# A block of TensorE matmul measurements appended after the last feed-forward layer, reading its hidden-state tile and the last weight tiles

A Trainium2 kernel in Tile, reviewed for correctness before it was run.

## The reference

~~~python
import math
import jax, jax.numpy as jnp
from jax import lax
import numpy as np
D_MODEL = 1024
BATCH = 1
SEQ = 256
DEPTH = 2
N_A_LAYERS = (DEPTH + 1) // 2
N_B_LAYERS = DEPTH - N_A_LAYERS
HEAD_DIM = 64
MEM_HEADS = 4
MEM_WIDTH = MEM_HEADS * HEAD_DIM
PRIMARY_WIDTH = D_MODEL - MEM_WIDTH
B_HEADS = PRIMARY_WIDTH // HEAD_DIM
CONV_CH = PRIMARY_WIDTH
CONV_WIDTH = 31
D_FF = 256 * ((8 * D_MODEL // 3 + 255) // 256)
MOBA_BLOCK = 256
MOBA_TOPK = 3
Q_CHUNK = 16
ROPE_THETA = 500000.0
ROPE_DIM = HEAD_DIM // 4
EPS = 1e-6
kernel_name = 'conformer_conv_moba_yoco_hybrid'
def rms_norm(x, g):
    xf = x.astype(jnp.float32)
    y = xf * lax.rsqrt(jnp.mean(xf * xf, axis=-1, keepdims=True) + EPS)
    return (y * g.astype(jnp.float32)).astype(x.dtype)
def layer_norm(x, g, b):
    xf = x.astype(jnp.float32)
    xc = xf - jnp.mean(xf, axis=-1, keepdims=True)
    y = xc * lax.rsqrt(jnp.mean(xc * xc, axis=-1, keepdims=True) + EPS)
    return (y * g.astype(jnp.float32) + b.astype(jnp.float32)).astype(x.dtype)
def swiglu(x, w_gate, w_up, w_down):
    return (jax.nn.silu(x @ w_gate) * (x @ w_up)) @ w_down
def partial_rope(x, positions):
    half = ROPE_DIM // 2
    inv_freq = 1.0 / (ROPE_THETA ** (jnp.arange(0, ROPE_DIM, 2, dtype=jnp.float32) / ROPE_DIM))
    ang = positions.astype(jnp.float32)[..., None] * inv_freq
    cos = jnp.cos(ang)[:, :, None, :]
    sin = jnp.sin(ang)[:, :, None, :]
    xr = x[..., :ROPE_DIM].astype(jnp.float32)
    x1, x2 = xr[..., :half], xr[..., half:]
    rot = jnp.concatenate([x1 * cos - x2 * sin, x2 * cos + x1 * sin], axis=-1)
    return jnp.concatenate([rot.astype(x.dtype), x[..., ROPE_DIM:]], axis=-1)
def conformer_conv(u, dw_kernel, dw_bias, ln_g, ln_b):
    a, gate = jnp.split(u, 2, axis=-1)
    h = a * jax.nn.sigmoid(gate)
    h = lax.conv_general_dilated(h, dw_kernel.astype(h.dtype), window_strides=(1,),
                                 padding=[(CONV_WIDTH - 1, 0)],
                                 dimension_numbers=('NWC', 'WIO', 'NWC'),
                                 feature_group_count=CONV_CH) + dw_bias
    return jax.nn.silu(layer_norm(h, ln_g, ln_b))
def memory_attention(q, mem_n, w_mem_kv, q_g, k_g):
    B, S = q.shape[:2]
    M = mem_n.shape[1]
    k, v = jnp.split(mem_n @ w_mem_kv, 2, axis=-1)
    k = rms_norm(k.reshape(B, M, MEM_HEADS, HEAD_DIM), k_g)
    v = v.reshape(B, M, MEM_HEADS, HEAD_DIM)
    q = rms_norm(q.reshape(B, S, MEM_HEADS, HEAD_DIM), q_g)
    logits = jnp.einsum('bshd,bmhd->bhsm', q, k).astype(jnp.float32) * (HEAD_DIM ** -0.5)
    p = jax.nn.softmax(logits, axis=-1).astype(v.dtype)
    return jnp.einsum('bhsm,bmhd->bshd', p, v).reshape(B, S, MEM_WIDTH)
def shared_moba_kv(h, positions, kv_norm_g, w_kv, k_norm_g):
    B, S, _ = h.shape
    k, v = jnp.split(rms_norm(h, kv_norm_g) @ w_kv, 2, axis=-1)
    k = partial_rope(rms_norm(k.reshape(B, S, B_HEADS, HEAD_DIM), k_norm_g), positions)
    v = v.reshape(B, S, B_HEADS, HEAD_DIM)
    n_blocks = -(-S // MOBA_BLOCK)
    pad = n_blocks * MOBA_BLOCK - S
    def to_blocks(t):
        t = jnp.pad(t, ((0, 0), (0, pad), (0, 0), (0, 0)))
        return t.reshape(B, n_blocks, MOBA_BLOCK, B_HEADS, HEAD_DIM).transpose(0, 3, 1, 2, 4)
    k_blocks = to_blocks(k)
    v_blocks = to_blocks(v)
    k_mean = jnp.mean(k_blocks.astype(jnp.float32), axis=3).astype(k_blocks.dtype)
    return k_blocks, v_blocks, k_mean
def moba_attention(q, k_blocks, v_blocks, k_mean):
    B, S, H, Dh = q.shape
    n_blocks = k_blocks.shape[2]
    topk = min(MOBA_TOPK, n_blocks)
    n_chunks = S // Q_CHUNK
    scale = Dh ** -0.5
    q_chunks = q.reshape(B, n_chunks, Q_CHUNK, H, Dh).transpose(1, 0, 3, 2, 4)
    b_idx = jnp.arange(B)[:, None, None, None]
    h_idx = jnp.arange(H)[None, :, None, None]
    def chunk_attend(args):
        q_c, c = args
        start = c * Q_CHUNK
        own = start // MOBA_BLOCK
        gate = jnp.einsum('bhqd,bhnd->bhqn', q_c, k_mean).astype(jnp.float32)
        gate = jnp.where(jnp.arange(n_blocks) < own, gate, -jnp.inf)
        _, sel = lax.top_k(gate, topk)
        valid = jnp.arange(topk) < own
        k_sel = k_blocks[b_idx, h_idx, sel]
        v_sel = v_blocks[b_idx, h_idx, sel]
        k_own = lax.dynamic_index_in_dim(k_blocks, own, axis=2, keepdims=False)
        v_own = lax.dynamic_index_in_dim(v_blocks, own, axis=2, keepdims=False)
        s_sel = jnp.einsum('bhqd,bhqnjd->bhqnj', q_c, k_sel).astype(jnp.float32) * scale
        s_sel = jnp.where(valid[:, None], s_sel, -jnp.inf)
        s_own = jnp.einsum('bhqd,bhjd->bhqj', q_c, k_own).astype(jnp.float32) * scale
        q_pos = start + jnp.arange(Q_CHUNK)
        k_pos = own * MOBA_BLOCK + jnp.arange(MOBA_BLOCK)
        s_own = jnp.where(k_pos[None, :] <= q_pos[:, None], s_own, -jnp.inf)
        logits = jnp.concatenate([s_sel.reshape(B, H, Q_CHUNK, topk * MOBA_BLOCK), s_own], axis=-1)
        p = jax.nn.softmax(logits, axis=-1).astype(v_blocks.dtype)
        p_sel = p[..., :topk * MOBA_BLOCK].reshape(B, H, Q_CHUNK, topk, MOBA_BLOCK)
        p_own = p[..., topk * MOBA_BLOCK:]
        return (jnp.einsum('bhqnj,bhqnjd->bhqd', p_sel, v_sel)
                + jnp.einsum('bhqj,bhjd->bhqd', p_own, v_own))
    out = lax.map(chunk_attend, (q_chunks, jnp.arange(n_chunks)))
    return out.transpose(1, 0, 3, 2, 4).reshape(B, S, H * Dh)
def setup_inputs(seed: int = 0) -> dict:
    key = jax.random.key(seed)
    it = iter(jax.random.split(key, 64))
    def w(shape, fan_in):
        return jax.random.normal(next(it), shape, jnp.float32) * fan_in ** -0.5
    def gain(shape):
        return 1.0 + 0.01 * jax.random.normal(next(it), shape, jnp.float32)
    def bias(shape):
        return 0.01 * jax.random.normal(next(it), shape, jnp.float32)
    x = jax.random.normal(next(it), (BATCH, SEQ, D_MODEL), jnp.float32)
    mem = jax.random.normal(next(it), (BATCH, 256, D_MODEL), jnp.float32)
    offsets = jax.random.randint(next(it), (BATCH, 1), 0, 8192, dtype=jnp.int32)
    positions = (offsets + jnp.arange(SEQ, dtype=jnp.int32)[None, :]).astype(jnp.int32)
    return {
        'x': x, 'mem': mem, 'positions': positions,
        'ffn1_norm_g': gain((DEPTH, D_MODEL)),
        'ffn1_w_gate': w((DEPTH, D_MODEL, D_FF), D_MODEL),
        'ffn1_w_up': w((DEPTH, D_MODEL, D_FF), D_MODEL),
        'ffn1_w_down': w((DEPTH, D_FF, D_MODEL), D_FF),
        'mix_norm_g': gain((DEPTH, D_MODEL)),
        'mem_norm_g': gain((DEPTH, D_MODEL)),
        'w_mem_kv': w((DEPTH, D_MODEL, 2 * MEM_WIDTH), D_MODEL),
        'mem_q_norm_g': gain((DEPTH, HEAD_DIM)),
        'mem_k_norm_g': gain((DEPTH, HEAD_DIM)),
        'w_o': w((DEPTH, PRIMARY_WIDTH + MEM_WIDTH, D_MODEL), PRIMARY_WIDTH + MEM_WIDTH),
        'ffn2_norm_g': gain((DEPTH, D_MODEL)),
        'ffn2_w_gate': w((DEPTH, D_MODEL, D_FF), D_MODEL),
        'ffn2_w_up': w((DEPTH, D_MODEL, D_FF), D_MODEL),
        'ffn2_w_down': w((DEPTH, D_FF, D_MODEL), D_FF),
        'a_w_in': w((N_A_LAYERS, D_MODEL, 2 * CONV_CH + MEM_WIDTH), D_MODEL),
        'a_dw_kernel': w((N_A_LAYERS, CONV_WIDTH, 1, CONV_CH), CONV_WIDTH),
        'a_dw_bias': bias((N_A_LAYERS, CONV_CH)),
        'a_ln_g': gain((N_A_LAYERS, CONV_CH)),
        'a_ln_b': bias((N_A_LAYERS, CONV_CH)),
        'kv_norm_g': gain((D_MODEL,)),
        'w_kv': w((D_MODEL, 2 * PRIMARY_WIDTH), D_MODEL),
        'k_norm_g': gain((HEAD_DIM,)),
        'b_w_in': w((N_B_LAYERS, D_MODEL, PRIMARY_WIDTH + MEM_WIDTH), D_MODEL),
        'b_q_norm_g': gain((N_B_LAYERS, HEAD_DIM)),
    }
def reference(x, mem, positions, ffn1_norm_g, ffn1_w_gate, ffn1_w_up, ffn1_w_down,
              mix_norm_g, mem_norm_g, w_mem_kv, mem_q_norm_g, mem_k_norm_g, w_o,
              ffn2_norm_g, ffn2_w_gate, ffn2_w_up, ffn2_w_down,
              a_w_in, a_dw_kernel, a_dw_bias, a_ln_g, a_ln_b,
              kv_norm_g, w_kv, k_norm_g, b_w_in, b_q_norm_g):
    B, S, _ = x.shape
    h = x
    shared_kv = None
    for layer in range(DEPTH):
        if layer == N_A_LAYERS:
            shared_kv = shared_moba_kv(h, positions, kv_norm_g, w_kv, k_norm_g)
        h = h + 0.5 * swiglu(rms_norm(h, ffn1_norm_g[layer]), ffn1_w_gate[layer],
                             ffn1_w_up[layer], ffn1_w_down[layer])
        hn = rms_norm(h, mix_norm_g[layer])
        if layer < N_A_LAYERS:
            u = hn @ a_w_in[layer]
            primary = conformer_conv(u[..., :2 * CONV_CH], a_dw_kernel[layer], a_dw_bias[layer],
                                     a_ln_g[layer], a_ln_b[layer])
            q_mem = u[..., 2 * CONV_CH:]
        else:
            j = layer - N_A_LAYERS
            u = hn @ b_w_in[j]
            q = rms_norm(u[..., :PRIMARY_WIDTH].reshape(B, S, B_HEADS, HEAD_DIM), b_q_norm_g[j])
            k_blocks, v_blocks, k_mean = shared_kv
            primary = moba_attention(partial_rope(q, positions), k_blocks, v_blocks, k_mean)
            q_mem = u[..., PRIMARY_WIDTH:]
        mem_out = memory_attention(q_mem, rms_norm(mem, mem_norm_g[layer]), w_mem_kv[layer],
                                   mem_q_norm_g[layer], mem_k_norm_g[layer])
        h = h + jnp.concatenate([primary, mem_out], axis=-1) @ w_o[layer]
        h = h + 0.5 * swiglu(rms_norm(h, ffn2_norm_g[layer]), ffn2_w_gate[layer],
                             ffn2_w_up[layer], ffn2_w_down[layer])
    return h
_drawn_inputs = setup_inputs
def setup_inputs(seed=0):
    import zlib
    import numpy as np
    out = dict(_drawn_inputs(seed))
    spreads = {}
    factors = {'ffn1_norm_g': 8.0,
     'mix_norm_g': 8.0,
     'mem_norm_g': 8.0,
     'mem_q_norm_g': 8.0,
     'mem_k_norm_g': 8.0,
     'ffn2_norm_g': 8.0,
     'a_dw_bias': 35.936,
     'a_ln_g': 64.0,
     'a_ln_b': 64.0,
     'kv_norm_g': 34.272,
     'k_norm_g': 35.813,
     'b_q_norm_g': 38.359}
    for name, (base, spread) in spreads.items():
        noise = np.random.default_rng([zlib.crc32(name.encode()), seed]).standard_normal(out[name].shape)
        drawn = base * np.exp(spread * noise) if base else spread * noise
        out[name] = __import__('jax').numpy.asarray(drawn.astype(out[name].dtype))
    for name, factor in factors.items():
        out[name] = (out[name] * factor).astype(out[name].dtype)
    return out
~~~

## The kernel before

This version passed the check below.

Parts that the change does not touch are left out, as marked.

~~~python
from contextlib import ExitStack
import numpy as np
import concourse.bass as bass
import concourse.tile as tile
from concourse import mybir
from concourse._compat import with_exitstack
F32 = mybir.dt.float32
F32R = mybir.dt.float32r
BF16 = mybir.dt.bfloat16
I32 = mybir.dt.int32
AF = mybir.ActivationFunctionType
ALU = mybir.AluOpType
AX = mybir.AxisListType
P = 128
DM = 1024
KD = DM // P
SEQ = 256
NT = SEQ // P
DFF = 2816
KF = DFF // P
HD = 64
MEM_HEADS = 4
MW = MEM_HEADS * HD
PW = DM - MW
BH = PW // HD
NPAIR = BH // 2
CC = PW // P
TAPS = 31
PAD = TAPS - 1
ROT = 16
HALF = ROT // 2
EPS = 1e-6
SCALE = HD ** -0.5
CH = 2048
HC = 1024
NB = 2 * MW
WARM = 13
MASKED = 1e30
GROUP = 512
REST = PW - GROUP
FREQS = P // 2
BLOCK = P - PAD
BLOCKS = (SEQ + BLOCK - 1) // BLOCK
WINDOWS = ((0, 0), (0, 1), (1, 1), (1, 2))
D_SPEC = 0
D_FWD = HC
D_INV = D_FWD + len(WINDOWS) * P
ND = D_INV + BLOCK
TERMS = 3 * 32
MEM_AT = 9
WIDE = HC + 64
TOKEN_AT = {**dict.fromkeys((*range(9, 11), *range(36, 44), *range(81, 87), *range(120, 124)), 40),
# ... lines 53 to 69 left out
AHEAD = 3
EARLY = 3
X_PIECES = [slice(0, 1), slice(1, 2), slice(2, 3), slice(3, 4), slice(4, 6), slice(6, 8)]
QUARTERS = [slice(i * CH // 4, (i + 1) * CH // 4) for i in range(4)]
HALVES = [slice(0, HC), slice(HC, CH)]
W_PIECES = [[slice(0, CH // 8), slice(CH // 8, CH // 4), *QUARTERS[1:]], HALVES, HALVES]
def x_columns(tiles):
    return slice(KD + tiles.start * SEQ if tiles.start else 0, KD + tiles.stop * SEQ)
ON_POOL = (("a1", 1), ("a3", 0), ("a3", 1), ("a4", 0), ("a4", 1), ("m0", 0))
ON_VECTOR = (("a0", 0), ("a1", 0), ("a3", 1), ("a4", 0), ("a5", 1), ("m0", 1))
OUT_KS = (6, 7, 0, 1, 2, 3, 4, 5)
INV_FREQ = [float.fromhex(h) for h in (
    "0x1.0000000000000p+0", "0x1.8d27600000000p-3", "0x1.3411900000000p-5", "0x1.ddee9e0000000p-8",
    "0x1.72ba420000000p-10", "0x1.1f91f00000000p-12", "0x1.be21880000000p-15", "0x1.5a0f4e0000000p-17")]
TWO_PI = 6.283185307179586
# ... lines 85 to 87 left out
ROUND = 12582912.0
V_FFN1, V_MIX, V_MEM, V_FFN2, V_KV = 0, 16, 32, 48, 64
V_CB = 72
V_LG = V_CB + CC
V_LB = V_LG + CC
V_QG = V_LB + CC
NV = V_QG + 2
G_MQ, G_MK, G_K, G_Q = 0, 1, 3, 4
NG = 5
C_ID, C_MASK, C_FREQ = 0, P, 2 * P
NCONST = 2 * P + HALF
@with_exitstack
def tile_kernel(ctx: ExitStack, tc: tile.TileContext, w, xT, memT, pos, vec, hg, const, spec, out):
    nc = tc.nc
    cp = ctx.enter_context(tc.tile_pool(name="cp", bufs=1))
    wp = ctx.enter_context(tc.tile_pool(name="wp", bufs=3))
    yp = ctx.enter_context(tc.tile_pool(name="yp", bufs=2))
    tp = ctx.enter_context(tc.tile_pool(name="tp", bufs=2))
    ps = ctx.enter_context(tc.tile_pool(name="ps", bufs=2, space=bass.MemoryType.PSUM))
    pads = []
    def apart(pool, size):
        pads.append(pool.tile([P, size // 4], F32, name=f"pad{len(pads)}", bufs=1))
    cst = cp.tile([P, NCONST], F32, name="cst")
    vt = cp.tile([P, NV], F32, name="vt")
    gt = cp.tile([P, NG * HD], F32, name="gt")
    pt = cp.tile([P, NT], I32, name="pt")
    xg = cp.tile([P, KD + KD * SEQ], F32, name="x")
# ... lines 115 to 117 left out
    mT = cp.tile([P, KD, SEQ], F32, name="mT", tag="t8k")
    ident = cst[:, C_ID:C_ID + P]
    busy = cp.tile([P, P], BF16, name="busy")
    nc.vector.memset(busy, 1.0)
    pw = ps.tile([P, 512], F32, name="pw", tag="sc", bufs=2)
    for i in range(WARM):
        nc.tensor.matmul(pw[:, :2 * P], busy, busy[:, None, :].to_broadcast([P, 2, P]), start=True, stop=True)
    onec = cp.tile([P, 1], F32, name="onec")
    nc.vector.memset(onec, 1.0 / DM)
    warm = cp.tile([P, 1], F32, name="warm")
    state = {"chunk": 0, "half": 0, "raw": None, "order": "", "last": {}, "between": None, "made": [], "opens": None}
    raws = [wp.tile([P, CH], F32, name=f"raw{n}", tag="raw", bufs=3) for n in range(2)]
    q = HC // 2
    def piece(src, cols):
        flat = src.rearrange("p c -> (p c)")
        return flat[P * cols.start:P * cols.stop].rearrange("(p c) -> p c", p=P)
    def behind(i, other):
        tc.add_manual_dep(i.ins, other.ins.name,
                          mybir.DependencyInfo(mybir.DependencyClass.NoSync, mybir.DependencyReason.DATA),
                          reason="issue order")
    def load_x(tiles, queue=nc.sync):
        own = x_columns(tiles)
        return queue.dma_start(xg[:, own], piece(xT, own))
    load_x(X_PIECES[0])
    late_x = list(X_PIECES[2:])
# ... lines 143 to 149 left out
    onel = cp.tile([P, 1], F32, name="onel")
    nc.vector.memset(onel, 1.0 / PW)
    onem = cp.tile([P, P], F32, name="onem")
    nc.vector.memset(onem, 1.0 / PW)
    mhalf = cp.tile([P, 16], F32, name="mhalf")
    nc.vector.memset(mhalf, -0.5)
    class Ordered:
        def __init__(self, engine, key):
            self.engine, self.key = engine, key
        def __getattr__(self, name):
            f = getattr(self.engine, name)
            def call(*a, **k):
                i = f(*a, **k)
                return in_order(self.key, i) if self.key in state["order"] else i
            return call
    dve, act, gps = Ordered(nc.vector, "V"), Ordered(nc.scalar, "A"), Ordered(nc.gpsimd, "G")
# ... lines 166 to 169 left out
    def in_order(engine, i):
        last = state["last"].get(engine)
        if engine in state["order"] and last is not None and last is not i:
            behind(i, last)
        state["last"][engine] = i
        return i
    def tables(func):
        behind(nc.scalar.activation(warm, onec, func), state["func"])
    def mmul(*a, **k):
        return in_order("P", nc.tensor.matmul(*a, **k))
    def transp(*a, **k):
        i = in_order("P", nc.tensor.transpose(*a, **k))
        if state["between"] is not None:
            behind(i, state["between"])
            state["between"] = i
    def load_chunk(n):
        if n < 2:
            return raws[n]
        raw = wp.tile([P, CH], F32, name=f"raw{n}", tag="raw", bufs=3)
        if n < len(W_PIECES):
            for cols in W_PIECES[n]:
                state["sync"] = nc.sync.dma_start(raw[:, cols], piece(w[n], cols))
        else:
            state["sync"] = nc.sync.dma_start(raw, w[n])
        return raw
    def half_hi():
        n, h = state["chunk"], state["half"]
        if h == 0:
            state["raw"] = load_chunk(n)
        raw = state["raw"][:, h * HC:(h + 1) * HC]
        at = slice(TOKEN_AT.get(n, 0), TOKEN_AT.get(n, 0) + HC)
        wh = wp.tile([P, WIDE], F32R, name=f"wh{n}_{h}", tag="wh", bufs=4)[:, at]
        wl = wp.tile([P, WIDE], F32R, name=f"wl{n}_{h}", tag="wl", bufs=4)[:, at]
        state["chunk"], state["half"] = (n, 1) if h == 0 else (n + 1, 0)
        q = HC // 2 if n < 2 else HC
        parts = [slice(c, c + q) for c in range(0, HC, q)]
        def hi(s):
            state["act"] = act.activation(wh[:, s], raw[:, s], AF.Copy)
            return state["act"]
        def lo(s):
            state["dve"] = dve.tensor_tensor(wl[:, s], raw[:, s], wh[:, s].bitcast(F32), op=ALU.subtract)
            if state["opens"] is not None:
                behind(state["dve"], state["opens"])
                state["opens"] = None
            return state["dve"]
        return wh, wl, parts, hi, lo
    def make(n):
        for _ in range(n):
            wh, wl, parts, hi, lo = half_hi()
            for s in parts:
                hi(s)
                lo(s)
            state["made"].append((wh, wl))
    def half_chunk():
        if not state["made"]:
            make(1)
        return state["made"].pop(0)
    def tiles_of(n_half):
        for n in range(n_half):
            wh, wl = half_chunk()
            for i in range(8):
                yield wh[:, i * P:(i + 1) * P], wl[:, i * P:(i + 1) * P]
    def mm3(o, wt, y, k, first, last, **kw):
        h, l = wt
        i = mmul(o, h, y[:, k, 0], start=first, stop=False, **kw)
        mmul(o, h, y[:, k, 1], start=False, stop=False, **kw)
        mmul(o, l, y[:, k, 0], start=False, stop=last, **kw)
        return i
    def mm2(o, wt, y, k, first, last, turn=None):
        h, l = wt
        a = mmul(o, h, y[:, k].rearrange("p a s -> p (a s)"), start=first, stop=False)
        if turn is not None:
            state["between"] = a
            turn()
            last_turn, state["between"] = state["between"], None
        b = mmul(o[:, :SEQ], l, y[:, k, 0], start=False, stop=last)
        if turn is not None:
            behind(b, last_turn)
    def mm_group2(o, y, turns):
        for k, wt in enumerate(tiles_of(1)):
            mm2(o, wt, y, k, k == 0, k == KD - 1, turns.get(k))
    def both_halves(name, o, tag):
        c = tp.tile([P, SEQ], F32, name=name + "c", tag="cvq")
        act.activation(c, o[:, SEQ:], AF.Copy)
        a = tp.tile([P, SEQ], F32, name=name, tag=tag)
        dve.tensor_tensor(a, o[:, :SEQ], c, op=ALU.add)
        return a
    def mm3_tok(o, wh, wl, y, t, k, c, first, last):
        s = slice(t * P, (t + 1) * P)
        mmul(o, y[:, k, 0, s], wh[:, c], start=first, stop=False)
        mmul(o, y[:, k, 0, s], wl[:, c], start=False, stop=False)
        mmul(o, y[:, k, 1, s], wh[:, c], start=False, stop=last)
    def psum(name, tag="mm", bufs=4):
        return ps.tile([P, 512], F32, name=name, tag=tag, bufs=bufs)
    def y_tiles(name):
        return yp.tile([P, KD, 2, SEQ], F32R, name=name, tag="y")
# ... lines 266 to 274 left out
    def square_sum(name, acc, src, first, adder=gps):
        if first:
            act.activation(acc, src, AF.Square)
        else:
            sq = tp.tile([P, SEQ], F32, name=name, tag="sq")
            act.activation(sq, src, AF.Square)
            adder.tensor_tensor(acc, acc, sq, op=ALU.add)
    def mean_cols(name, acc):
        pr = psum(name + "p", "aux", 2)
        for i in range(NT):
            mmul(pr[:, i:i + 1], acc[:, i * P:(i + 1) * P], onec, start=True, stop=True)
        v = tp.tile([P, NT], F32, name=name + "v", tag="rv")
        state["stat"] = dve.tensor_scalar(v, pr[:, :NT], EPS, None, op0=ALU.add)
        return v
    def rstd_cols(name, acc):
        v = mean_cols(name, acc)
        r = tp.tile([P, NT], F32, name=name, tag="rc", bufs=3)
        gps.tensor_tensor(r, v, mhalf[:, :NT], op=ALU.pow)
        return r
    def query_eps(name, v):
        e = cp.tile([P, NT], F32, name=name, tag="qe")
        dve.tensor_scalar(e, v, HD * EPS, None, op0=ALU.mult)
        return e
    def bcast_rows(name, r):
        pb = psum(name + "p", "aux", 2)
        for i in range(NT):
            transp(pb[:, i * P:(i + 1) * P], r[:, i:i + 1].to_broadcast([P, P]), ident)
        state["rows"] = state["last"]["P"]
        rb = tp.tile([P, SEQ], F32, name=name, tag="rb")
        dve.tensor_copy(rb, pb[:, :SEQ])
        return rb
    def new_acc(name):
        return tp.tile([P, SEQ], F32, name=name, tag="acc")
    def ffn(name, y, acc, nexts, store=False, quick=False, hook=None, after=None, hook_down=None, r=None, plan=None,
            early=None, turns=()):
        plan = plan or {}
        rows_at = [j for (j, _, _), what in plan.items() if what == "rows"]
        first = acc is None
        if first:
            apart(cp, 32)
        hs = cp.tile([P, KF, 2, SEQ], F32R, name=name + "hs", tag="hs")
        rb = None if r is None else bcast_rows(name + "nb", r)
        halves = {}
        norm = {"r": r}
        def mean():
            norm["r"] = rstd_cols(name + "nr", acc)
        def rows():
            norm["rb"] = bcast_rows(name + "nb", norm["r"])
            for turn in turns:
                turn()
        def planned(j, which):
            return {k: {"mean": mean, "rows": rows}.get(what, what) for (jj, w_, k), what in plan.items()
                    if (jj, w_) == (j, which)}
        def gated(j, g, h, rb):
            dve.tensor_tensor(g, g, rb, op=ALU.mult)
            s = tp.tile([P, SEQ], F32, name=f"{name}s{j}", tag="s")
            state["func"] = act.activation(s, g, AF.Silu)
            if callable(h):
                h = h()
            dve.tensor_tensor(h, h, s, op=ALU.mult)
            act.activation(hs[:, j, 0], h, AF.Copy)
            dve.tensor_tensor(hs[:, j, 1], h, hs[:, j, 0].bitcast(F32), op=ALU.subtract)
        for j in range(KF):
            if hook and j > 1:
                with tc.issue_after(state["act"].ins), tc.issue_after(state["dve"].ins), \
                        tc.issue_after(state["sync"].ins):
                    hook(j)
            if first and j == 0:
                four = [psum(f"{name}{'gu'[i % 2]}{i // 2}") for i in range(4)]
# ... lines 344 to 350 left out
                sq = cp.tile([P, KD, SEQ], F32, name="sq0", tag="kv")
# ... lines 352 to 363 left out
            if first and j in (2, 5):
                state["order"] = "P" if j == 2 else ""
            if first and j < 2:
                pg, pu = four[2 * j:2 * j + 2]
# ... lines 368 to 379 left out
            if early and j == 3:
                state["order"] = ""
            if first and j == 3:
                behind(state["dve"], state["stat"])
# ... lines 384 to 400 left out
        if after:
            tables(after)
        ys = [y_tiles(f"{name}y{i}") for i in range(len(nexts))]
        acc = new_acc(name + "acc")
        it = tiles_of(KD * KF // 8)
        for m in range(KD):
            po = psum(f"{name}o{m}")
# ... lines 408 to 410 left out
            both_sums = m < KD - 1
            for k in range(KF):
                if both_sums:
                    mm2(po, next(it), hs, k, k == 0, k == KF - 1)
                else:
                    mm3(po[:, :SEQ], next(it), hs, k, k == 0, k == KF - 1)
            if both_sums:
                d = both_halves(f"{name}d{m}", po, "g")
                dve.scalar_tensor_tensor(d, d, 0.5, rb, op0=ALU.mult, op1=ALU.mult)
            else:
                d = tp.tile([P, SEQ], F32, name=f"{name}d{m}", tag="g")
# ... lines 422 to 434 left out
    def heads_norm(name, t, n):
        sq = tp.tile([P, MW], F32, name=name + "q", tag="sq")
        act.activation(sq[:, :n * HD], t, AF.Square)
        ms = tp.tile([P, 4], F32, name=name + "m", tag="ms")
        dve.tensor_reduce(ms[:, :n], sq[:, :n * HD].rearrange("p (h d) -> p h d", d=HD), axis=AX.X, op=ALU.add)
        return ms
    def rope(name, q, cos, sin, a=None, b=None, on=lambda i: i):
        n, h = q.shape[1:3]
        if a is None:
            a = tp.tile([P, n, h, ROT], F32, name=name + "a", tag="ra")
            b = tp.tile([P, n, h, ROT], F32, name=name + "b", tag="rbb")
        def heads(table):
            return table[:, :, None, :].to_broadcast([P, n, h, table.shape[2]])
        on(dve.tensor_tensor(a, q[:, :, :, :ROT], heads(cos), op=ALU.mult))
        on(dve.tensor_tensor(b[:, :, :, :HALF], q[:, :, :, HALF:ROT], heads(sin[:, :, :HALF]), op=ALU.mult))
        on(dve.tensor_tensor(b[:, :, :, HALF:], q[:, :, :, :HALF], heads(sin[:, :, HALF:]), op=ALU.mult))
        on(dve.tensor_tensor(q[:, :, :, :ROT], a, b, op=ALU.add))
    def gain_b(g, n):
        return gt[:, None, g * HD:(g + 1) * HD].to_broadcast([P, n, HD])
    def to_heads_T(name, src, dst, pair0, t, tag="aux", scale=1.0):
        pp = psum(name, tag, 2)
# ... lines 456 to 459 left out
    def proj(name, y, *uses):
        os_ = [psum(f"{name}{t}") for t in range(NT)]
        n = MW * len(uses)
        per = HC // n
        for k0 in range(0, KD, per):
            wh, wl = half_chunk()
            for t in range(NT):
                for i in range(per):
                    k = k0 + i
                    mm3_tok(os_[t][:, :n], wh, wl, y, t, k, slice(i * n, (i + 1) * n), k == 0, k == KD - 1)
        for t in range(NT):
            for i, use in enumerate(uses):
                use(t, os_[t][:, i * MW:(i + 1) * MW])
    def keys(name, r, g, dst, pair0, rot, defer=None, gq=None, tag="aux"):
        scale = 1.0 if gq is None else vt[:, V_QG + gq:V_QG + gq + 1]
        def use(t, o):
            normed(t, taken_out(t, o))
        def taken_out(t, o):
            tt = tp.tile([P, MW], F32, name=f"{name}t{t}", tag="tok")
            act.activation(tt, o, AF.Copy, scale=r[:, t:t + 1])
            return tt
        def normed(t, tt):
            ms = heads_norm(f"{name}s{t}", tt, 4)
            v = tp.tile([P, 4], F32, name=f"{name}v{t}", tag="hv")
            dve.tensor_scalar(v, ms, 1.0 / HD, EPS, op0=ALU.mult, op1=ALU.add)
            rk = tp.tile([P, 4], F32, name=f"{name}r{t}", tag="hr")
            gps.tensor_tensor(rk, v, mhalf[:, :4], op=ALU.pow)
            t3 = tt.rearrange("p (h d) -> p h d", d=HD)
            dve.tensor_tensor(t3, t3, rk[:, :, None].to_broadcast([P, 4, HD]), op=ALU.mult)
            gps.tensor_tensor(t3, t3, gain_b(g, 4), op=ALU.mult)
            if rot:
                rope(f"{name}o{t}", t3[:, None], cosT[:, t:t + 1], sinT[:, t:t + 1])
            def turn():
                to_heads_T(f"{name}p{t}", tt, dst, pair0, t, tag, scale)
            if defer is None:
                turn()
            else:
                defer.append(turn)
        use.taken_out, use.normed = taken_out, normed
        return use
# ... lines 500 to 503 left out
    def attend_pair(name, qT, kT, v, vcol0, pair, causal, tag, done, pr, pT, o_tag=("mm", 4), pp_tag="aux"):
        hs = [slice(e * HD, (e + 1) * HD) for e in range(2)]
        S = [psum(f"{name}s{e}", tag, 2) for e in range(2)]
        spans = ((0, P), (P, 3 * P)) if causal else ((0, SEQ), (SEQ, 2 * SEQ))
        width = spans[1][1]
        opened = []
        for t, (lo, hi) in enumerate(spans):
            for e in range(2):
                i = mmul(S[e][:, lo:hi], qT[hs[e], pair, t * P:(t + 1) * P], kT[hs[e], pair, :hi - lo],
                         start=t == 0 or not causal, stop=not causal, skip_group_check=causal)
                if t:
                    behind(i, opened[e])
                opened.append(i)
        if causal:
            for e in range(2):
                mmul(S[e].rearrange("p (a b) -> p a b", b=2 * P)[:, :, :P], identb,
                     maskb[:, None, :].to_broadcast([P, 2, P]), start=False, stop=True, skip_group_check=True)
        yield
        nb = [tp.tile([P, NT], F32, name=f"{name}n{e}", tag="nb", bufs=4) for e in range(2)]
        for e in range(2):
            if causal:
                for t, (lo, hi) in enumerate(spans):
                    in_order("V", dve.tensor_reduce(nb[e][:, t:t + 1], S[e][:, lo:hi], axis=AX.X, op=ALU.min))
            else:
# ... lines 528 to 530 left out
        sm = [tp.tile([P, NT], F32, name=f"{name}u{e}", tag="sm", bufs=4) for e in range(2)]
        for e in range(2):
            for t, (lo, hi) in enumerate(spans):
                state["func"] = in_order("A", act.activation(
                    pr[e][:, lo:hi], S[e][:, lo:hi], AF.Exp, bias=nb[e][:, t:t + 1], scale=-1.0,
                    accum_out=sm[e][:, t:t + 1]))
        yield
        for e in range(2):
            rs = tp.tile([P, NT], F32, name=f"{name}rs{e}", tag="rs", bufs=4)
            in_order("V", dve.reciprocal(rs, sm[e]))
            for t, (lo, hi) in enumerate(spans):
                in_order("V", dve.tensor_scalar(pr[e][:, lo:hi], pr[e][:, lo:hi], rs[:, t:t + 1], None,
                                                      op0=ALU.mult))
# ... lines 544 to 578 left out
    def mem_kv(layer, y, rm):
        kT = cp.tile([P, 2, SEQ], F32, name=f"mk{layer}", tag="mk")
        v = cp.tile([P, NT, MW], F32, name=f"mv{layer}", tag="mv")
# ... lines 582 to 619 left out
    def prepare(j):
# ... lines 621 to 630 left out
        if j == 13:
            pm = psum("cbm", "aux", 2)
            mmul(pm[:, :CC], onem, vt[:, V_CB:V_CB + CC], start=True, stop=True)
            total = tp.tile([P, 1], F32, name="cbt", tag="cbt", bufs=1)
# ... lines 635 to 639 left out
        if j == 14:
            posf = cp.tile([P, NT], F32, name="posf")
            dve.tensor_copy(posf, pt)
            ang = cp.tile([P, NT, HALF], F32, name="ang")
            for i in range(NT):
                dve.tensor_scalar(ang[:, i], cst[:, C_FREQ:C_FREQ + HALF], posf[:, i:i + 1], None, op0=ALU.mult)
            for shift, dst in ((0.25, cosT), (0.0, sinT)):
                kk = tp.tile([P, NT, HALF], F32, name="kk", tag="kk")
                dve.tensor_scalar(kk, ang, 1.0 / TWO_PI, shift, op0=ALU.mult, op1=ALU.add)
                dve.tensor_scalar(kk, kk, ROUND, ROUND, op0=ALU.add, op1=ALU.subtract)
                rr = tp.tile([P, NT, HALF], F32, name="rr", tag="rr")
# ... lines 651 to 666 left out
        if j == 5:
# ... lines 668 to 671 left out
            dft.append(cp.tile([P, ND], F32, name="dft", tag="kv"))
# ... lines 673 to 675 left out
        macc = tp.tile([P, SEQ], F32, name="macc", tag="macc", bufs=1)
# ... lines 677 to 679 left out
    identb = cp.tile([P, P], BF16, name="identb")
    maskb = cp.tile([P, P], BF16, name="maskb")
    cosT = cp.tile([P, NT, ROT], F32, name="cosT")
    sinT = cp.tile([P, NT, ROT], F32, name="sinT")
    cosQ = cp.tile([P, NT, ROT], F32, name="cosQ")
    sinQ = cp.tile([P, NT, ROT], F32, name="sinQ")
    rm = cp.tile([P, NT], F32, name="rm")
    dft = []
    cb = cp.tile([P, CC], F32, name="cb")
    fwd = cp.tile([P, 2, len(WINDOWS) * P], F32R, name="fwd")
# ... lines 690 to 696 left out
    hc = cp.tile([P, KF * 2 * SEQ], F32, name="hc", tag="hs")
    taken = [0]
    def place(*shape):
        n = int(np.prod(shape))
        taken[0] += n
# ... lines 702 to 717 left out
    rows = cp.tile([P, 2, 2, SEQ], F32R, name="rows")
# ... lines 719 to 722 left out
    def taps():
        wc = wp.tile([P, WIDE], F32R, name="wc", tag="wh", bufs=4)[:, :HC]
# ... lines 725 to 730 left out
    def spectrum(wc):
# ... lines 732 to 738 left out
        act.activation(spectra[:, :, GROUP:], pc.rearrange("p (i c) -> p i c", i=2), AF.Copy)
    def columns(name, os_, n=GROUP, keep=0):
        per = HC // n
        for k0 in range(0, KD, per):
# ... lines 743 to 793 left out
    qT = cp.tile([P, 2, SEQ], F32, name="q0T", tag="q0T")
# ... lines 795 to 813 left out
    def queries0(t):
        o = mq[t][:, :MW]
        ms = heads_norm(f"mq0s{t}", o, 4)
        qg = tp.tile([P, MW], F32, name=f"mq0t{t}", tag="tok")
        q3 = qg.rearrange("p (h d) -> p h d", d=HD)
        dve.tensor_tensor(q3, o.rearrange("p (h d) -> p h d", d=HD), gain_b(G_MQ, 4), op=ALU.mult)
        v_ = tp.tile([P, 4], F32, name=f"mq0v{t}", tag="hv")
        dve.tensor_scalar(v_, ms, rr["e"][:, t:t + 1], None, op0=ALU.add)
        c = tp.tile([P, 4], F32, name=f"mq0c{t}", tag="hr")
        gps.tensor_tensor(c, v_, mhalf[:, :4], op=ALU.pow)
        def scaled():
            dve.tensor_tensor(q3, q3, c[:, :, None].to_broadcast([P, 4, HD]), op=ALU.mult)
        def turn():
            to_heads_T(f"mq0p{t}", qg, qT, 0, t, "sc")
        return scaled, turn
# ... lines 829 to 839 left out
    rr["r"] = tp.tile([P, NT], F32, name="cnr", tag="rc", bufs=3)
# ... lines 841 to 885 left out
    split = cp.tile([P, NT * 2 * PW], F32R, name="split", tag="kv")
# ... lines 887 to 949 left out
    vc = tp.tile([P, NT], F32, name="lnvc", tag="rv")
    dve.tensor_scalar(vc, pv[:, :NT], EPS, None, op0=ALU.add)
    rl = tp.tile([P, NT], F32, name="lnr", tag="rc", bufs=3)
# ... lines 953 to 959 left out
    kvs = cp.tile([P, (2 * NPAIR + 4) * SEQ], F32, name="kvs", tag="kv")
# ... lines 961 to 984 left out
    def z_of(c):
        ln[c] = tp.tile([P, SEQ], F32, name=f"lz{c}", tag="g")
# ... lines 987 to 989 left out
    for c in range(CC):
        p_ = tp.tile([P, SEQ], F32, name=f"lp{c}", tag="s")
# ... lines 992 to 1001 left out
    squares = cp.tile([P, KD, SEQ], F32, name="osq", tag="t8k")
# ... lines 1003 to 1056 left out
    (y,), acc = ffn("c", y, acc, (V_MIX + KD,), after=AF.Exp, r=rkv,
                    plan={(2, "g", 4): lambda: [turn() for turn in turns]})
    qT = cp.tile([P, KD, SEQ], F32, name="q1T", tag="t8k")
    cat = y_tiles("cat1")
    ys = y_tiles("oby")
    room = cp.tile([P, KF * 2 * SEQ], F32, name="room", tag="hs")
    taken = [0]
    def place(*shape):
        n = int(np.prod(shape))
        taken[0] += n
        piece = room[:, taken[0] - n:taken[0]]
        if len(shape) == 1:
            return piece
        names = [f"d{i}" for i in range(len(shape))]
        return piece.rearrange(f"p ({' '.join(names)}) -> p {' '.join(names)}", **dict(zip(names, shape)))
    steps = {}
    def step(name):
# ... lines 1074 to 1097 left out
    def _():
        steps["rq_sum"] = psum("rqp", "aux", 2)
        for t in range(NT):
            mmul(steps["rq_sum"][:, t:t + 1], acc[:, t * P:(t + 1) * P], onec, start=True, stop=True)
    @step("re")
    def _():
        V(dve.tensor_scalar(eps, steps["rq_sum"][:, :NT], EPS, HD * EPS, op0=ALU.add, op1=ALU.mult))
    def queries1(name, u, units, turned):
# ... lines 1106 to 1109 left out
        for j in range(4):
            for t in range(NT):
                @step(f"{name}.{j}{t}")
                def _(j=j, t=t):
                    if j == 0:
                        at[t] = psum(f"{name}J{t}")
                    wh, wl = halves[4 * u + j][:2]
                    for i in range(2):
                        k = 2 * j + i
                        mm3_tok(at[t], wh, wl, y, t, k, slice(i * 2 * MW, (i + 1) * 2 * MW), k == 0, k == KD - 1)
        for t in range(NT):
            def o3(t):
# ... lines 1122 to 1133 left out
            def _(t=t):
                V(dve.tensor_tensor(q[:, t], o3(t), c[:, t, :, None].to_broadcast([P, n, HD]), op=ALU.mult))
        own = q[:, :, turned]
        ra, rb_ = (place(NT, own.shape[2], ROT) for _ in range(2))
        @step(f"{name}.rope")
        def _():
            rope(name, own, cosQ, sinQ, ra, rb_, V)
        for h0, (unit, pair0) in zip((0, 4), units):
            @step(f"{unit}.T")
# ... lines 1143 to 1153 left out
    def heads_pair(name, p, qT, kT, v, pair, causal, kc):
        pTs = pTs2[p % 2]
        hs = [slice(e * HD, (e + 1) * HD) for e in range(2)]
        vc = [slice(pair * P + e * HD, pair * P + (e + 1) * HD) for e in range(2)]
        spans = ((0, P), (P, 3 * P)) if causal else ((0, SEQ), (SEQ, 2 * SEQ))
# ... lines 1159 to 1163 left out
        def _():
            S = at["S"] = [psum(f"{name}s{e}", *(("mm", 4) if p % 2 else ("sc", 2))) for e in range(2)]
            opened = []
            for t, (lo, hi) in enumerate(spans):
                for e in range(2):
                    i = mmul(S[e][:, lo:hi], qT[hs[e], pair, t * P:(t + 1) * P], kT[hs[e], pair, :hi - lo],
                             start=t == 0 or not causal, stop=not causal, skip_group_check=causal)
                    if t:
                        behind(i, opened[e])
                    opened.append(i)
        if causal:
            @step(f"{name}.K")
            def _():
                S = at["S"]
                for e in range(2):
                    mmul(S[e].rearrange("p (a b) -> p a b", b=2 * P)[:, :, :P], identb,
                         maskb[:, None, :].to_broadcast([P, 2, P]), start=False, stop=True, skip_group_check=True)
        for e in range(2):
            @step(f"{name}.mn{e}")
            def _(e=e):
                S = at["S"][e]
                if causal:
                    for t, (lo, hi) in enumerate(spans):
                        V(dve.tensor_reduce(nb[e][:, t:t + 1], S[:, lo:hi], axis=AX.X, op=ALU.min))
                else:
                    V(dve.tensor_reduce(nb[e], S.rearrange("p (t k) -> p t k", t=NT), axis=AX.X, op=ALU.min))
            @step(f"{name}.ex{e}")
            def _(e=e):
                for t, (lo, hi) in enumerate(spans):
                    state["func"] = A(act.activation(pr[e][:, lo:hi], at["S"][e][:, lo:hi], AF.Exp,
                                                           bias=nb[e][:, t:t + 1], scale=-1.0,
                                                           accum_out=sm[e][:, t:t + 1]))
            def divide(e, on, keep):
                for t, (lo, hi) in enumerate(spans):
                    keep(on.tensor_scalar(pr[e][:, lo:hi], pr[e][:, lo:hi], rs[e][:, t:t + 1], None, op0=ALU.mult))
            @step(f"{name}.rc{e}")
# ... lines 1200 to 1223 left out
        def _():
            o = at["o"] = psum(f"{name}o", *(("aux", 2) if kc in (CC - 2, CC - 1) else ()))
            for e in range(2):
                mmul(o[hs[e], :SEQ], v[:, 0, vc[e]], pTs[e][:, :SEQ], start=True, stop=False)
            for e in range(2):
                if causal:
                    mmul(o[hs[e], P:SEQ], v[:, 1, vc[e]], pTs[e][:, SEQ:SEQ + P], start=False, stop=True)
                else:
                    mmul(o[hs[e], :SEQ], v[:, 1, vc[e]], pTs[e][:, SEQ:], start=False, stop=True)
        @step(f"{name}.hi")
        def _():
# ... lines 1235 to 1244 left out
    def output(mp):
        at = {}
        def product(h, i):
            wh, wl = halves[8 + 4 * h + mp][:2]
            for j, k in enumerate(OUT_KS[4 * h:4 * h + 4]):
                s = slice((i * 4 + j) * P, (i * 4 + j + 1) * P)
                opens = h == 0 and j == 0
                first = mm3(at["o"][:, i * SEQ:(i + 1) * SEQ], (wh[:, s], wl[:, s]), cat, k, opens and i == 0,
                            h == 1 and j == 3, skip_group_check=True)
                if opens and i == 0:
                    at["first"] = first
# ... lines 1256 to 1262 left out
        for i in range(2):
# ... lines 1264 to 1275 left out
            def _(m=m, gm=gm):
                V(dve.scalar_tensor_tensor(ys[:, m, 1], x[:, m], gm, ys[:, m, 0].bitcast(F32), op0=ALU.mult,
                                                 op1=ALU.subtract))
            @step(f"e{m}.q")
            def _(m=m):
                A(act.activation(squares[:, m], x[:, m], AF.Square))
            @step(f"e{m}.a")
            def _(m=m):
                seen.append(m)
                if len(seen) > 1:
                    G(gps.tensor_tensor(sums, squares[:, seen[0]] if len(seen) == 2 else sums, squares[:, m],
                                              op=ALU.add))
    kT, v = kv1
    queries1("p", 0, (("mq", NPAIR), ("b0", 0)), slice(4, 8))
    queries1("r", 1, (("b1", 2), ("b2", 4)), slice(0, 8))
    for i in range(2):
        heads_pair(f"m{i}", i, qT[:, NPAIR:], kT, v, i, False, CC + i)
    for i in range(NPAIR):
        heads_pair(f"a{i}", 2 + i, qT, kTs, vs, i, True, i)
    for mp in range(KD // 2):
        output(mp)
    state["order"] = "PVAG"
    for name in MIX1:
        steps[name]()
    state["order"] = ""
    y, acc = ys, sums
    ffn("d", y, acc, (), store=True, plan={(2, "g", 4): "rows"})
    assert state["chunk"] * CH * P == w.shape[0] * CH * P, state
def _pack_weights(np_, d):
    parts = []
    def a_tiles(m, ks, ncol):
        return m.reshape(ks, P, ncol, P).transpose(1, 2, 0, 3)
    def chunks(t):
        t = t.reshape(P, -1, CH)
        parts.append(t.transpose(1, 0, 2))
    def pair(m0, m1, n):
        a, b = a_tiles(m0, KD, n), a_tiles(m1, KD, n)
        chunks(np_.stack([a, b], axis=2))
    def blocks(m, n):
        return m.reshape(KD, P, m.shape[1] // n, n).transpose(1, 2, 0, 3)
    def cols(m, n=NB):
        chunks(blocks(m, n))
    def out_w(m):
        chunks(a_tiles(m, KD, KD))
    def out_pairs(m):
        t = a_tiles(m, KD, KD)[:, :, list(OUT_KS)].reshape(P, KD, 2, 4, P)
        chunks(t.transpose(0, 2, 1, 3, 4))
    def ffn_kv(which, layer, memory):
        pair(d[f"{which}_w_gate"][layer], d[f"{which}_w_up"][layer], KF)
        if memory:
            up = parts.pop()
            cols(d["w_mem_kv"][layer])
            kv = parts.pop()
            parts.append(np_.concatenate([up[:MEM_AT], kv, up[MEM_AT:]], axis=0))
        chunks(a_tiles(d[f"{which}_w_down"][layer], KF, KD))
    ffn_kv("ffn1", 0, True)
    head = parts[0][:2].reshape(2, P, 2, KD, P).transpose(1, 3, 0, 2, 4).reshape(P, 2, CH)
    parts[0] = np_.concatenate([head.transpose(1, 0, 2), parts[0][2:]], axis=0)
# ... lines 1334 to 1347 left out
    packed = np_.ascontiguousarray(np_.concatenate(parts, axis=0))
    for n, pieces in enumerate(W_PIECES):
        packed[n] = _in_pieces(np_, packed[n], pieces)
    return packed
def _in_pieces(np_, a, pieces):
    return np_.concatenate([a[:, s].reshape(-1) for s in pieces]).reshape(a.shape)
def _pack_vectors(np_, d):
    def c(v):
# ... lines 1356 to 1361 left out
    parts.append(np_.tile(np_.stack([d["mem_q_norm_g"][1], d["b_q_norm_g"][0]], axis=1), (2, 1)))
    return np_.ascontiguousarray(np_.concatenate(parts, axis=1))
def _spectral(np_, d):
    f = np_.arange(FREQS)
    def rows(n):
        a = 2 * np_.pi / P * f[:, None] * n[None, :]
        t = np_.concatenate([np_.cos(a), -np_.sin(a)], axis=0)
        t[FREQS] = np_.cos(np_.pi * n)
        return t
    out = np_.zeros((P, ND), np_.float32)
    c = rows(PAD - np_.arange(TAPS))
    real = np_.concatenate([c[:FREQS], c[FREQS:FREQS + 1], c[1:FREQS]], axis=0)
    imag = np_.concatenate([-c[FREQS:], c[FREQS:]], axis=0)
    imag[0] = imag[FREQS] = 0.0
    for i in range(3):
        r = slice(32 * i, 32 * i + TAPS)
        out[r, :P], out[r, P:2 * P] = real.T, imag.T
        out[r, 2 * P:HC] = d["a_dw_kernel"][0, :, 0, :]
    whole = rows(np_.arange(P))
    for i, (t, b) in enumerate(WINDOWS):
        n = t * P + np_.arange(P) - (b * BLOCK - PAD)
        inside = (n >= 0) & (n < P)
# ... lines 1384 to 1395 left out
def kernel(**inputs):
    import concourse.bacc as bacc
    from concourse.bass_utils import run_bass_kernel_spmd
    d = {k: np.asarray(v) for k, v in inputs.items()}
    def tr(a):
        return np.ascontiguousarray(a[0].T.reshape(KD, P, SEQ).transpose(1, 0, 2))
    hg = np.concatenate([d["mem_q_norm_g"][0], d["mem_k_norm_g"][0], d["mem_k_norm_g"][1],
                         d["k_norm_g"], d["b_q_norm_g"][0]])
    arrays = {
        "w": _pack_weights(np, d),
        "xT": _in_pieces(np, np.concatenate([d["ffn1_norm_g"][0].reshape(KD, P).T, tr(d["x"]).reshape(P, KD * SEQ)],
                                            axis=1), [x_columns(s) for s in X_PIECES]),
        "memT": tr(d["mem"]),
        "pos": np.ascontiguousarray(d["positions"].reshape(NT, P).T),
        "vec": _pack_vectors(np, d),
        "hg": np.ascontiguousarray(np.broadcast_to(hg[None, :], (P, NG * HD))),
        "const": _constants(np),
        "spec": _spectral(np, d),
    }
    nc = bacc.Bacc("TRN2", target_bir_lowering=False, num_devices=1)
    args = [nc.dram_tensor(f"in_{n}", a.shape, mybir.dt.from_np(a.dtype), kind="ExternalInput").ap()
            for n, a in arrays.items()]
    out = nc.dram_tensor("out", (KD, P, SEQ), F32, kind="ExternalOutput").ap()
    with tile.TileContext(nc, schedule_with_timeline_sim=True) as tc:
        tile_kernel(tc, *args, out)
    r = run_bass_kernel_spmd(nc, [{f"in_{n}": a for n, a in arrays.items()}], core_ids=[0])
    got = r.results[0]["out"]
    return np.ascontiguousarray(got.reshape(DM, SEQ).T)[None]
~~~

## The change

After the finished kernel, `bench` issues a fixed list of matmul streams so that a profile shows how the cost per matmul depends on the operands. It varies width, bank alternation, stationary reuse, start offset, inner step, broadcast, row count and dtype, and runs the list twice. It reuses data already on chip: the last layer's `hs` tile and the most recent `wh`/`wl` halves. The products go to fresh PSUM tiles that nothing reads, so the kernel's output stays as it was.

~~~diff
--- before.py
+++ after.py
@@ -199,8 +199,9 @@
         raw = state["raw"][:, h * HC:(h + 1) * HC]
         at = slice(TOKEN_AT.get(n, 0), TOKEN_AT.get(n, 0) + HC)
         wh = wp.tile([P, WIDE], F32R, name=f"wh{n}_{h}", tag="wh", bufs=4)[:, at]
         wl = wp.tile([P, WIDE], F32R, name=f"wl{n}_{h}", tag="wl", bufs=4)[:, at]
+        state["recent"] = (wh, wl)
         state["chunk"], state["half"] = (n, 1) if h == 0 else (n + 1, 0)
         q = HC // 2 if n < 2 else HC
         parts = [slice(c, c + q) for c in range(0, HC, q)]
         def hi(s):
@@ -219,8 +220,50 @@
             for s in parts:
                 hi(s)
                 lo(s)
             state["made"].append((wh, wl))
+    def bench(hs, recent):
+        state["order"] = "P"
+        flat = hs.rearrange("p k a s -> p (k a s)")
+        wide = flat.bitcast(BF16)
+        h = [recent[0][:, i * P:(i + 1) * P] for i in range(8)]
+        l = [recent[1][:, i * P:(i + 1) * P] for i in range(8)]
+        full = [flat[:, k * 512:(k + 1) * 512] for k in range(KF)]
+        half = [flat[:, k * 512:k * 512 + 256] for k in range(KF)]
+        own = [flat[:, (k + 11) * 512:(k + 11) * 512 + P] for k in range(8)]
+        def run(name, products, banks=1):
+            os_ = [psum(f"z{name}{b}") for b in range(banks)]
+            n = len(products)
+            for i, (st, mv) in enumerate(products):
+                o = os_[i % banks]
+                cols = int(np.prod(mv.shape[1:]))
+                o = o[:, :cols] if len(mv.shape) == 2 else o[:, :cols].rearrange("p (a b) -> p a b", a=mv.shape[1])
+                mmul(o, st, mv, start=i < banks, stop=i >= n - banks, skip_group_check=True)
+        def shifted(d, n=512):
+            return [flat[:, k * 512 + d:k * 512 + d + n] for k in range(8)]
+        R = range(8)
+        for turn in range(2):
+            t = "ab"[turn]
+            run(t + "triple", [p for k in R for p in ((h[k], full[k]), (l[k], half[k]))])
+            run(t + "wide", [(h[k], full[k]) for k in R for _ in range(2)])
+            run(t + "half", [(h[k], half[k]) for k in R for _ in range(2)])
+            run(t + "banks", [(h[k], full[k]) for k in R for _ in range(2)], 2)
+            run(t + "same", [(h[0], full[0]) for k in R for _ in range(2)])
+            run(t + "own", [(own[k], full[k]) for k in R for _ in range(2)])
+            for d in (2, 4, 8, 16, 32):
+                run(t + f"by{d}", [(h[k], shifted(d)[k]) for k in R for _ in range(2)])
+            run(t + "step2", [(h[k], flat[:, k * 1024:(k + 1) * 1024:2]) for k in R for _ in range(2)])
+            run(t + "step4", [(h[k % 4], flat[:, k % 4 * 2048:(k % 4 + 1) * 2048:4]) for k in R for _ in range(2)])
+            run(t + "inter", [(h[k], full[k].rearrange("p (a s) -> p s a", a=2)) for k in R for _ in range(2)])
+            run(t + "rows", [(h[k], flat[:, k * 1024:(k + 1) * 1024].rearrange("p (a s) -> p a s", s=16)[:, ::2]) for k in R for _ in range(2)])
+            run(t + "again", [(h[k], flat[:, None, k * 512:k * 512 + 16].to_broadcast([P, 32, 16])) for k in R for _ in range(2)])
+            run(t + "line", [(h[k], flat[:, None, k * 512:k * 512 + 4].to_broadcast([P, 128, 4])) for k in R for _ in range(2)])
+            run(t + "short", [(h[k][:64], full[k][:64]) for k in R for _ in range(2)])
+            run(t + "bf", [(wide[:, k * 256 + 8192:k * 256 + 8192 + P], wide[:, k * 1024:k * 1024 + 512]) for k in R for _ in range(2)])
+            run(t + "bfh", [(wide[:, k * 256 + 8192:k * 256 + 8192 + P], wide[:, k * 1024:k * 1024 + 256]) for k in R for _ in range(2)])
+            run(t + "bfs", [(wide[:, k * 256 + 8192:k * 256 + 8192 + P], wide[:, k * 1024:(k + 1) * 1024:2]) for k in R for _ in range(2)])
+            run(t + "f32", [(own[k].bitcast(F32), full[k].bitcast(F32)) for k in R])
+        state["order"] = ""
     def half_chunk():
         if not state["made"]:
             make(1)
         return state["made"].pop(0)
@@ -312,8 +355,9 @@
         first = acc is None
         if first:
             apart(cp, 32)
         hs = cp.tile([P, KF, 2, SEQ], F32R, name=name + "hs", tag="hs")
+        state["held"] = hs
         rb = None if r is None else bcast_rows(name + "nb", r)
         halves = {}
         norm = {"r": r}
         def mean():
@@ -1299,8 +1343,9 @@
         steps[name]()
     state["order"] = ""
     y, acc = ys, sums
     ffn("d", y, acc, (), store=True, plan={(2, "g", 4): "rows"})
+    bench(state["held"], state["recent"])
     assert state["chunk"] * CH * P == w.shape[0] * CH * P, state
 def _pack_weights(np_, d):
     parts = []
     def a_tiles(m, ks, ncol):
~~~

## The check

The check is the build for the chip, then a run in the instruction-level simulator with its race detector on. The run must end, and the outputs must be finite and agree with the reference within bounds. The ways it can end:

A. it passes
B. a data race: two accesses to the same memory (SBUF, PSUM or DRAM) that nothing orders, a PSUM bank conflict among them
C. a semaphore race: a wait that different increments can meet, or an increment or clear that is not ordered with a wait and can change what the wait sees
D. deadlock or hang: instructions wait on each other for ever, whether the build finds the cycle, the simulator stops, or the run times out
E. NaN or inf turns up in an output or on the way
F. wrong values: finite, but they differ from the reference by more than the check allows
G. a read of memory that was never written or still holds another tile's data, or an access out of bounds
H. the build refuses the kernel: no space, an operand or instruction that the hardware rules do not allow, or a check of the builder such as low-precision accumulation
I. the chip stops the program with an error

## The review, before the run

**Output path.** `bench` is called after `ffn("d", ..., store=True)`. It writes only tiles made by `psum(f"z{name}{b}")`. No output DMA depends on them, so wrong finite outputs are unlikely.

**Tile lifetime.** `state["held"]` ends as layer d's `hs`, the last user of tag "hs". `state["recent"]` ends as the last `wh`/`wl` pair, and no later tile of those tags exists. `make` runs `hi` and `lo` on every part. All 22 rows of `hs` are written in both halves. No stale or unwritten read found.

**Indices.** `flat` has 22·512 = 11264 columns.
- `own` ends at 18·512+128 = 9344.
- `step2` and `step4` end at 8192.
- `by32` ends at 4128.
- `wide` has 22528 columns. Its stationary slices end at 8192+7·256+128 = 10112 and its moving slices at 8192.

All are in range.

**PSUM and order.** Every product fits one bank: 512 fp32 columns at most. `start=i < banks` opens each bank with a product at least as wide as the later ones; "triple" opens with 512 columns and adds 256. Tag "mm" has four slots. Each z tile is touched only by TensorE and is released after its own matmuls. The `behind` edges form a forward chain from the last matmul of layer d. The readers that free older "mm" slots do not wait on that chain, so there is no cycle. Names are unique across both turns. There are no hand-written semaphores.

**Build.** The doubtful operands are the F32R moving patterns with a non-unit inner step: `flat[:, k * 1024:(k + 1) * 1024:2]`, `step4`, and "inter" with inner step 256. The size-changing `flat.bitcast(BF16)` is another; the visible code otherwise bitcasts only between F32R and F32. PSUM destinations are contiguous fp32 at partition 0. Nothing in the code settles whether each F32R pattern is accepted.

**Numerics, the least trusted place.** `wide = flat.bitcast(BF16)` does not convert values. It cuts each four-byte element into two bf16 numbers. Odd columns are the high halves and have ordinary magnitudes. Even columns are the low halves: mantissa bits read as sign, exponent and mantissa.

The split `hs[:, j, 1] = h - hs[:, j, 0]` only makes sense if F32R rounds; if it keeps more bits than bf16, the low halves are not all zero.
- Suppose rounding clears the low 12 bits. Four arbitrary bits remain: the sign and the top three exponent bits. Biased exponents are then 0, 32, ..., 224, and magnitudes reach 2^97.
- Both operands of "bf" come from `wide`. For an even stationary column and an even moving column, 2^97·2^97, 2^97·2^65, 2^97·2^33 and 2^65·2^65 all exceed the fp32 limit near 2^128.
- With evenly spread bits, that is 6 of 64 exponent pairs per term.
- Each output sums 128 rows over 16 products, so almost every even/even output overflows, and opposite signs give inf − inf = NaN.
- If more bits survive, the exponents are finer and reach higher. If F32R is stored unrounded, about 1 low half in 256 is already an inf or NaN pattern.

"bfh" has the same operands at half width. "bfs" is worse, because its step of 2 selects only low halves as the moving operand. The Trainium skill's "TensorE: Matmul & The Clock Gate" gives fp32 accumulation into PSUM, so nothing clamps these sums.

The F32R and F32 streams multiply ordinary layer values and weights. Their sums over at most 16 products stay finite.

The non-finite sums reach only PSUM tiles that nobody reads. The outcome turns on whether the run rejects a non-finite instruction result or looks only at outputs. Rejection on the way seems the more likely behaviour.

Chances: A 0.29, B 0.01, C 0.01, D 0.02, E 0.45, F 0.01, G 0.03, H 0.17, I 0.01.

Forecast: E.

## The result

The version produced NaN or inf.

~~~text
NonfiniteError: unnamed has 14273 nonfinite elements, 21.77886962890625%
~~~

## The repair

A later version passed the same check. Against the failing version:

~~~diff
--- before.py
+++ after.py
@@ -218,19 +218,22 @@
         for _ in range(n):
             wh, wl, parts, hi, lo = half_hi()
             for s in parts:
                 hi(s)
                 lo(s)
             state["made"].append((wh, wl))
     def bench(hs, recent):
         state["order"] = "P"
         flat = hs.rearrange("p k a s -> p (k a s)")
-        wide = flat.bitcast(BF16)
+        zb = tp.tile([P, 512], BF16, name="zb", tag="g")
+        zs = tp.tile([P, 512], BF16, name="zs", tag="s")
+        act.activation(zb, flat[:, :512].bitcast(F32), AF.Copy)
+        act.activation(zs, flat[:, 512:1024].bitcast(F32), AF.Copy)
         h = [recent[0][:, i * P:(i + 1) * P] for i in range(8)]
         l = [recent[1][:, i * P:(i + 1) * P] for i in range(8)]
         full = [flat[:, k * 512:(k + 1) * 512] for k in range(KF)]
         half = [flat[:, k * 512:k * 512 + 256] for k in range(KF)]
         own = [flat[:, (k + 11) * 512:(k + 11) * 512 + P] for k in range(8)]
         def run(name, products, banks=1):
             os_ = [psum(f"z{name}{b}") for b in range(banks)]
             n = len(products)
             for i, (st, mv) in enumerate(products):
@@ -252,21 +255,21 @@
             for d in (2, 4, 8, 16, 32):
                 run(t + f"by{d}", [(h[k], shifted(d)[k]) for k in R for _ in range(2)])
             run(t + "step2", [(h[k], flat[:, k * 1024:(k + 1) * 1024:2]) for k in R for _ in range(2)])
             run(t + "step4", [(h[k % 4], flat[:, k % 4 * 2048:(k % 4 + 1) * 2048:4]) for k in R for _ in range(2)])
             run(t + "inter", [(h[k], full[k].rearrange("p (a s) -> p s a", a=2)) for k in R for _ in range(2)])
             run(t + "rows", [(h[k], flat[:, k * 1024:(k + 1) * 1024].rearrange("p (a s) -> p a s", s=16)[:, ::2]) for k in R for _ in range(2)])
             run(t + "again", [(h[k], flat[:, None, k * 512:k * 512 + 16].to_broadcast([P, 32, 16])) for k in R for _ in range(2)])
             run(t + "line", [(h[k], flat[:, None, k * 512:k * 512 + 4].to_broadcast([P, 128, 4])) for k in R for _ in range(2)])
             run(t + "short", [(h[k][:64], full[k][:64]) for k in R for _ in range(2)])
-            run(t + "bf", [(wide[:, k * 256 + 8192:k * 256 + 8192 + P], wide[:, k * 1024:k * 1024 + 512]) for k in R for _ in range(2)])
-            run(t + "bfh", [(wide[:, k * 256 + 8192:k * 256 + 8192 + P], wide[:, k * 1024:k * 1024 + 256]) for k in R for _ in range(2)])
-            run(t + "bfs", [(wide[:, k * 256 + 8192:k * 256 + 8192 + P], wide[:, k * 1024:(k + 1) * 1024:2]) for k in R for _ in range(2)])
+            run(t + "bf", [(zs[:, k % 4 * P:(k % 4 + 1) * P], zb) for k in R for _ in range(2)])
+            run(t + "bfh", [(zs[:, k % 4 * P:(k % 4 + 1) * P], zb[:, :256]) for k in R for _ in range(2)])
+            run(t + "bfs", [(zs[:, k % 4 * P:(k % 4 + 1) * P], zb[:, ::2]) for k in R for _ in range(2)])
             run(t + "f32", [(own[k].bitcast(F32), full[k].bitcast(F32)) for k in R])
         state["order"] = ""
     def half_chunk():
         if not state["made"]:
             make(1)
         return state["made"].pop(0)
     def tiles_of(n_half):
         for n in range(n_half):
             wh, wl = half_chunk()
~~~

## Why

**The fault.** `wide = flat.bitcast(BF16)` relabels the bytes of the layer's `hs` tile without converting any value. Each four-byte F32R element becomes two bf16 numbers. The odd column is the high half and has an ordinary magnitude. The even column is the low half, where leftover mantissa bits are read as sign and exponent.

The streams "bf", "bfh" and "bfs" take both operands from `wide`. In "bf", the stationary slice `wide[:, k * 256 + 8192:k * 256 + 8192 + P]` and the moving slice `wide[:, k * 1024:k * 1024 + 512]` both start on even columns. An output in an even partition and an even column is therefore a sum of low half times low half.

**Arithmetic.** If the split leaves four leading bits in a low half, its exponent reaches 2^97. Products such as 2^97·2^33 or 2^65·2^65 are 2^130, above the fp32 limit near 2^128. A sum of that size becomes inf in PSUM, and infs of opposite sign added there give NaN. If one factor is a high half of ordinary size, the product stays finite.

**What the message fixes.**
- 14273 elements at 21.77886962890625 % means 65536 elements, that is 128 × 512. The 256-column "bfh" product does not fit that size; "bf" and "bfs" products do.
- In "bf" only a quarter of the outputs, 16384, pair low with low, so the ceiling is 25 % as long as the low halves stop at 2^97. The count lies just under it, at 87.1 % of those outputs.
- In "bfs" every moving column is a low half, so on the same condition the ceiling would be 50 %.
- `state["order"] = "P"` chains the matmuls in code order. "abf" is the first stream in the list to use `wide`.

These point to a "bf" product of the first turn. Nothing copies the z tiles out, and the kernel's output has 262144 elements (KD × P × SEQ), so the check objected to a value on the way, not to a kernel output.

**The repair.** The two `act.activation(..., AF.Copy)` lines write real bf16 conversions of `flat[:, :512]` and `flat[:, 512:1024]` into `zb` and `zs`. The three changed `run` lines use those tiles, so every bf16 operand is an ordinary rounded value and the sums stay finite. This cures the cause, and the check is left as it was. All other streams are unchanged and passed with it: strided F32R, broadcasts, "short" and "f32".

The tags "g" and "s" only find room: 512 bf16 columns fill the same 1024 bytes per partition as a 256-column F32 tile. The repair also alters what is measured. "bfs" now streams 256 columns instead of 512, and one moving tile serves every `k`. Neither change is needed for finiteness.

**Not settled.** The tool prints `unnamed`, so the exact instruction is inferred. Evenly spread leftover bits would make nearly all 16384 low-low outputs non-finite. Why 2111 stayed finite is not shown, nor how many bits F32R keeps. Since the run stopped there, it does not show whether the kernel's own output was right.

## On a chip

Probably only the checker objects: by the code, the inf and NaN values land in z tiles that nothing reads. The Trainium skill's "PSUM — Partial Sum Buffer" says PSUM data persist across executes, but that a `first_mm` matmul overwrites what it writes, so a later group that starts properly would not inherit them. This was not run on a chip.

## The review in hindsight

The review named the line, the mechanism and the letter. The deciding step was "It cuts each four-byte element into two bf16 numbers", followed by working out which output positions pair two low halves and finding 2^97·2^33 above the fp32 limit. It then weighed whether the run would object to values that nobody reads, and chose rejection on the way.

One estimate was not tested as written. The review's "almost every even/even output overflows" is about sums over 16 products, with evenly spread leftover bits. The message reports one result: if it is a "bf" product, 14273 of its 16384 even/even outputs, or 87.1 %, are non-finite, and which of the 16 products it is is not shown. The count, just under a quarter of a 128 × 512 result, fits the even/even pattern.

The largest rival, 0.29 on a pass, rested on the run ignoring values that nobody reads. The next, 0.17 on a build refusal, mainly over strided F32R moving patterns, is closed by the repair: those streams are unchanged there and passed.

## What to carry to other kernels

When a bitcast changes the element size, ask what number each new element is: the low half of a 4-byte float read as bf16 can have a huge exponent. Multiply the worst magnitudes of both operands before trusting that a measurement stream is harmless. Results that nothing reads can still fail a run that rejects non-finite values on the way. Use a converting copy for bf16 operands, and recount the widths when the operands are replaced.
